# A change to a kernel

A Trainium2 kernel in Tile. Each change is traced through the code before it is run; then its result is given, and at the end why.

## The inputs

From the reference program:

~~~python
D_MODEL = 1024
BATCH = 1
SEQ = 1024
DEPTH = 1
MEM_LEN = 256
RET_HEADS = 8
RET_DK = 64
RET_DV = 64
RET_CHUNK = 128
RET_WIDTH = RET_HEADS * RET_DV
RET_THETA_BASE = 10000.0
DIFF_HEADS = 4
DIFF_DQK = 64
DIFF_DV = 2 * DIFF_DQK
DIFF_WIDTH = DIFF_HEADS * DIFF_DV
Q_BLOCK = 128
MIX_WIDTH = RET_WIDTH + DIFF_WIDTH
RET_QK_COLS = RET_HEADS * RET_DK
DIFF_QK_COLS = DIFF_HEADS * 2 * DIFF_DQK
IN_SIZES = (RET_QK_COLS, RET_QK_COLS, RET_WIDTH, RET_WIDTH, DIFF_QK_COLS, DIFF_QK_COLS, DIFF_WIDTH)
IN_COLS = 2 * RET_QK_COLS + 2 * RET_WIDTH + 2 * DIFF_QK_COLS + DIFF_WIDTH
XATTN_HEADS = 4
XATTN_DH = D_MODEL // XATTN_HEADS
FFN_HIDDEN = -(-(8 * D_MODEL) // (3 * 256)) * 256
EPS = 1e-6
kernel_name = "hymba_retention_diffattn_memxattn_swiglu"
_drawn_inputs = setup_inputs
def setup_inputs(seed: int = 0) -> dict:
    key = jax.random.key(seed)
    ks = jax.random.split(key, 24)
    f32 = jnp.float32
    def w(k, shape, fan_in):
        return jax.random.normal(k, shape, f32) * (fan_in ** -0.5)
    def gain(k, shape):
        return 1.0 + 0.02 * jax.random.normal(k, shape, f32)
    L = DEPTH
    return {
        "x": jax.random.normal(ks[0], (BATCH, SEQ, D_MODEL), f32),
        "mem": jax.random.normal(ks[1], (BATCH, MEM_LEN, D_MODEL), f32),
        "norm_mix": gain(ks[2], (L, D_MODEL)),
        "w_in": w(ks[3], (L, D_MODEL, IN_COLS), D_MODEL),
        "diff_q_gain": gain(ks[4], (L, DIFF_DQK)),
        "diff_k_gain": gain(ks[5], (L, DIFF_DQK)),
        "diff_lambda": 0.1 * jax.random.normal(ks[6], (L, 4, DIFF_DQK), f32),
        "diff_subln": gain(ks[7], (L, DIFF_DV)),
        "group_scale": gain(ks[8], (L, MIX_WIDTH)),
        "w_out": w(ks[9], (L, MIX_WIDTH, D_MODEL), MIX_WIDTH),
        "norm_x": gain(ks[10], (L, D_MODEL)),
        "norm_mem": gain(ks[11], (L, D_MODEL)),
        "xq": w(ks[12], (L, D_MODEL, D_MODEL), D_MODEL),
        "xkv": w(ks[13], (L, D_MODEL, 2 * D_MODEL), D_MODEL),
        "xq_gain": gain(ks[14], (L, XATTN_DH)),
        "xk_gain": gain(ks[15], (L, XATTN_DH)),
        "xo": w(ks[16], (L, D_MODEL, D_MODEL), D_MODEL),
        "norm_ffn": gain(ks[17], (L, D_MODEL)),
        "w_gate": w(ks[18], (L, D_MODEL, FFN_HIDDEN), D_MODEL),
        "w_up": w(ks[19], (L, D_MODEL, FFN_HIDDEN), D_MODEL),
        "w_down": w(ks[20], (L, FFN_HIDDEN, D_MODEL), FFN_HIDDEN),
    }
def setup_inputs(seed=0):
    import zlib
    import numpy as np
    out = dict(_drawn_inputs(seed))
    spreads = {}
    factors = {'diff_q_gain': 6.183,
     'diff_k_gain': 5.316,
     'diff_subln': 5.216,
     'group_scale': 4.805,
     'norm_x': 8.0,
     'norm_mem': 8.0,
     'xq_gain': 8.0,
     'xk_gain': 8.0,
     'norm_ffn': 13.698}
    for name, (base, spread) in spreads.items():
        noise = np.random.default_rng([zlib.crc32(name.encode()), seed]).standard_normal(out[name].shape)
        drawn = base * np.exp(spread * noise) if base else spread * noise
        out[name] = __import__('jax').numpy.asarray(drawn.astype(out[name].dtype))
    for name, factor in factors.items():
        out[name] = (out[name] * factor).astype(out[name].dtype)
    return out
~~~

## The kernel

This version passes the check below.

~~~python
from contextlib import ExitStack
import numpy as np
import concourse.bacc as bacc
import concourse.bass as bass
import concourse.tile as tile
from concourse import bass_utils, mybir
F32 = mybir.dt.float32
F32R = mybir.dt.float32r
I32 = mybir.dt.int32
AF = mybir.ActivationFunctionType
ALU = mybir.AluOpType
AX = mybir.AxisListType
P = 128
S = 1024
D = 1024
NT = 8
KB = 8
M = 256
HID = 2816
NH = HID // P
EPS = 1e-6
MAGIC = 0x5F3759DF
FFN_CHUNKS = [4, 4, 4, 4, 4, 2]
G_MIX, G_MEM, G_GS, G_SUB, G_DQ, G_DK, G_XQ, G_XK = 0, 8, 16, 24, 25, 26, 27, 29
NG = 31
U_RET, U_DIF, U_OUT, U_KV, U_XQ, U_XO, U_GU, U_DN = 0, 16, 28, 36, 52, 60, 68, 112
NU = 134
NW, NST, NT4, NH1, NH5, LEAD = 11, 3, 6, 12, 8, 4
TC = {}
PIN = True
AT_R = (0, 2, 3, 5)
AT_D = (0, 2, 3)
def body(ctx, tc, a, out):
    nc = tc.nc
    ve, sc, gp, sp = nc.vector, nc.scalar, nc.gpsimd, nc.sync
    class pe:
        @staticmethod
        def matmul(*args, **kw):
            return tc.keep_in_program_order(nc.tensor.matmul(*args, **kw))
        @staticmethod
        def transpose(*args, **kw):
            return tc.keep_in_program_order(nc.tensor.transpose(*args, **kw))
    cp = ctx.enter_context(tc.tile_pool(name="const", bufs=1))
    big = ctx.enter_context(tc.tile_pool(name="big", bufs=2))
    stp = ctx.enter_context(tc.tile_pool(name="stp", bufs=NST))
    up = ctx.enter_context(tc.tile_pool(name="up", bufs=NW))
    kvp = ctx.enter_context(tc.tile_pool(name="kvp", bufs=2))
    tp4 = ctx.enter_context(tc.tile_pool(name="tp4", bufs=NT4))
    sm = ctx.enter_context(tc.tile_pool(name="sm", bufs=2))
    drp = ctx.enter_context(tc.tile_pool(name="drp", bufs=1, space=bass.MemoryType.DRAM))
    ps_mm = ctx.enter_context(tc.tile_pool(name="ps_mm", bufs=2, space=bass.MemoryType.PSUM))
    ps_s = ctx.enter_context(tc.tile_pool(name="ps_s", bufs=2, space=bass.MemoryType.PSUM))
    ps_ms = ctx.enter_context(tc.tile_pool(name="ps_ms", bufs=2, space=bass.MemoryType.PSUM))
    def t4(name, dt=F32):
        return tp4.tile([P, 1024], dt, tag="t4", name=name)
    def kv8(name, dt=F32):
        return kvp.tile([P, 2, 1024], dt, tag="kv", name=name)
    def mm(name):
        return ps_mm.tile([P, 512], F32, tag="mm", name=name)
    def ms(name):
        return ps_ms.tile([P, 512], F32, tag="ms", name=name)
    def s2(name):
        return ps_s.tile([P, 1024], F32, tag="S", name=name)
    def small(n, tag, name):
        return sm.tile([P, n], F32, tag=tag, name=name)
    def bc(ap, n):
        return ap.unsqueeze(2).broadcast_to([ap.shape[0], ap.shape[1], n])
    def low(eng, dst, src, hi):
        eng.tensor_tensor(out=dst, in0=src, in1=hi.bitcast(F32), op=ALU.subtract)
    def raw(name):
        return stp.tile([P, 1024], F32, tag="st", name=name)
    def unit(i, name, eng=None, pool=None, heng=None, stage=raw, pin=False):
        st = stage(f"st_{name}")
        sp.dma_start(st, a["w"][i])
        hi, lo = ((pool or up).tile([P, 1024], F32R, tag="w", name=f"u{x}_{name}") for x in "hl")
        if heng is None:
            c = sc.copy(hi, st)
            if pin:
                tc.keep_in_program_order(c)
        else:
            heng.tensor_copy(hi, st)
        low(eng or gp, lo, st, hi)
        return hi, lo
    def mm3(ps, pairs, start=True, stop=True):
        n = len(pairs)
        for i, ((lh, ll), (rh, rl)) in enumerate(pairs):
            pe.matmul(ps, lh, rh, start=start and i == 0, stop=False)
            pe.matmul(ps, lh, rl, start=False, stop=False)
            pe.matmul(ps, ll, rh, start=False, stop=stop and i == n - 1)
    def mmf(ps, pairs):
        n = len(pairs)
        for i, (l, r) in enumerate(pairs):
            pe.matmul(ps, l, r, start=i == 0, stop=i == n - 1)
    def rsqrt(ss, n, mean, name):
        xh = small(32, "rs_x", f"rx_{name}")[:, :n]
        y = small(32, "rs_y", f"ry_{name}")[:, :n]
        w = small(32, "rs_w", f"rw_{name}")[:, :n]
        ve.tensor_scalar(out=xh, in0=ss, scalar1=-0.5 * mean, scalar2=-0.5 * EPS, op0=ALU.mult, op1=ALU.add)
        ve.tensor_scalar(out=ss, in0=ss, scalar1=mean, scalar2=EPS, op0=ALU.mult, op1=ALU.add)
        ve.tensor_scalar(out=y.bitcast(I32), in0=ss.bitcast(I32), scalar1=1, scalar2=None,
                         op0=ALU.logical_shift_right)
        ve.tensor_scalar(out=y.bitcast(I32), in0=y.bitcast(I32), scalar1=-1, scalar2=MAGIC,
                         op0=ALU.mult, op1=ALU.add)
        for it in range(3):
            if n == 1:
                ve.scalar_tensor_tensor(out=w, in0=y, scalar=xh, in1=y, op0=ALU.mult, op1=ALU.mult)
            else:
                ve.tensor_tensor(out=w, in0=y, in1=y, op=ALU.mult)
                ve.tensor_tensor(out=w, in0=w, in1=xh, op=ALU.mult)
            dst = ss if it == 2 else y
            ve.scalar_tensor_tensor(out=dst, in0=w, scalar=1.5, in1=y, op0=ALU.add, op1=ALU.mult)
    def halves(name):
        return [big.tile([P, KB, 2, 512], F32R, tag="A", name=f"{name}{h}") for h in range(2)]
    def tok(hv, k, t):
        ap = hv[t // 4]
        o = (t % 4) * P
        return ap[:, k, 0, o:o + P], ap[:, k, 1, o:o + P]
    p1 = ExitStack()
    c1 = p1.enter_context(tc.tile_pool(name="c1", bufs=1))
    h1p = p1.enter_context(tc.tile_pool(name="h1p", bufs=NH1))
    h5p = p1.enter_context(tc.tile_pool(name="h5p", bufs=NH5))
    uqp = p1.enter_context(tc.tile_pool(name="uqp", bufs=2))
    t4p = p1.enter_context(tc.tile_pool(name="t4p", bufs=3))
    def h1(name, dt=F32):
        return h1p.tile([P, 256], dt, tag="h1", name=name)
    def t4b(name):
        return t4p.tile([P, 1024], F32, tag="t4b", name=name)
    def h5(name):
        return h5p.tile([P, P], F32, tag="h5", name=name)
    def const(pool, name, shape, eng=gp):
        t = pool.tile(list(shape), F32, tag=name, name=name)
        eng.dma_start(t, a[name])
        return t
    gains = const(cp, "gains", (P, NG), eng=sc)
    lam_t = c1.tile([P, 384], F32, tag="lam", name="lam_t")
    lamv = lam_t[:, 0:256].rearrange("p (a d) -> p a d", a=4)
    sc.dma_start(lamv, a["lamv"])
    xT = halves("xT")
    order = [("d", 0), ("r", 0), ("d", 1), ("r", 1), ("d", 2), ("r", 2), ("d", 3), ("r", 3)]
    def load_part(kind, g, i):
        if kind == "r":
            return unit(U_RET + 4 * g + i, f"r{g}_{i}", eng=gp, pin=PIN)
        return unit(U_DIF + 3 * g + i, f"d{g}_{i}", pool=uqp if i == 0 else up, pin=PIN)
    xst, xnt = {}, {}
    def load_xT(q, j, stage):
        st = stage(f"xs{q}_{j}")
        xst[q, j] = st.rearrange("p (k t) -> p k t", k=4)
        sp.dma_start(xst[q, j], a["xT"][:, 4 * j:4 * j + 4, 256 * q:256 * q + 256])
        if q:
            g = bc(gains[:, G_MIX + 4 * j:G_MIX + 4 * j + 4], 256)
            tc.keep_in_program_order(gp.tensor_tensor(out=xst[q, j], in0=xst[q, j], in1=g, op=ALU.mult))
    def load_x(t, stage):
        xnt[t] = stage(f"x_{t}")
        sp.dma_start(xnt[t], a["x"][t])
    def split_x(q, j):
        s3 = xst.pop((q, j))
        hv, o = xT[q // 2], 256 * (q % 2)
        if q:
            hi, lo = (hv[:, 4 * j:4 * j + 4, x, o:o + 256] for x in range(2))
            sc.copy(hi, s3)
            low(ve, lo, s3, hi)
            return
        for i in range(4):
            k = 4 * j + i
            g = gains[:, G_MIX + k:G_MIX + k + 1]
            sc.activation(hv[:, k, 0, o:o + 256], s3[:, i], AF.Copy, scale=g)
            ve.scalar_tensor_tensor(out=hv[:, k, 1, o:o + 256], in0=s3[:, i], scalar=g,
                                    in1=hv[:, k, 0, o:o + 256].bitcast(F32), op0=ALU.mult, op1=ALU.subtract)
    rstd = cp.tile([P, NT], F32, tag="rstd", name="rstd")
    rstd2 = cp.tile([P, NT], F32, tag="rstd2", name="rstd2")
    def token_norm(q):
        for t in (2 * q, 2 * q + 1):
            xt = xnt.pop(t)
            sc.activation(xt, xt, AF.Square, accum_out=rstd[:, t:t + 1])
        sl = rstd[:, 2 * q:2 * q + 2]
        with tc.high_priority():
            rsqrt(sl, 2, 1.0 / D, f"x{q}")
        ve.tensor_tensor(out=rstd2[:, 2 * q:2 * q + 2], in0=sl, in1=sl, op=ALU.mult)
    w0 = [unit(U_DIF, "d0_0", eng=ve, pool=uqp)]
    for j in range(2):
        load_xT(0, j, raw)
        split_x(0, j)
    w0 += [unit(U_DIF + i, f"d0_{i}", eng=ve, heng=ve, stage=t4) for i in (1, 2)]
    ones = const(cp, "ones", (P, 3))
    ident = const(cp, "ident", (P, P))
    tab = const(c1, "tab", (P, NT, 2, 32))
    causal = const(c1, "causal", (P, P))
    zeta = const(c1, "zeta", (P, 8))
    load_xT(1, 0, t4)
    load_xT(1, 1, t4)
    for t in range(2):
        load_x(t, t4)
    load_xT(2, 0, raw)
    load_xT(2, 1, raw)
    load_x(2, raw)
    load_x(3, t4)
    load_xT(3, 0, t4)
    load_xT(3, 1, t4)
    for t in range(4, 8):
        load_x(t, t4 if t < 7 else raw)
    gx = cp.tile([P, 11], F32, tag="gx", name="gx")
    ve.tensor_scalar(out=gx[:, 0:4], in0=gains[:, G_GS:G_GS + 4], scalar1=0.5, scalar2=None, op0=ALU.mult)
    ve.tensor_scalar(out=gx[:, 4:8], in0=gains[:, G_GS + 4:G_GS + 8], scalar1=gains[:, G_SUB:G_SUB + 1],
                     scalar2=0.8, op0=ALU.mult, op1=ALU.mult)
    ve.tensor_scalar(out=gx[:, 8:9], in0=gains[:, G_DK:G_DK + 1], scalar1=0.125, scalar2=None, op0=ALU.mult)
    ve.tensor_scalar(out=gx[:, 9:11], in0=gains[:, G_XK:G_XK + 2], scalar1=1.0 / 16, scalar2=None, op0=ALU.mult)
    ve.tensor_tensor(out=gx[:, 9:11], in0=gx[:, 9:11], in1=gains[:, G_XQ:G_XQ + 2], op=ALU.mult)
    Rs = []
    for i in range(2):
        r = c1.tile([P, P], F32, tag=f"R{i}", name=f"R{i}")
        gp.memset(r, 0.0)
        Rs.append(r)
    mix_d = drp.tile([KB, P, S], F32, tag="mix", name="mix_d")
    mixT = [None, None]
    def to_mix(om, kb, gain):
        mx = []
        def half(h, last):
            pt = ms(f"mt_{kb}_{h}")
            for t in range(4):
                pe.transpose(pt[:, t * P:t * P + P], om[:, (4 * h + t) * P:(4 * h + t + 1) * P], ident)
            if last:
                sc.activation(mixT[h][:, kb, 0, :], pt, AF.Copy, scale=gain)
                ve.scalar_tensor_tensor(out=mixT[h][:, kb, 1, :], in0=pt, scalar=gain,
                                        in1=mixT[h][:, kb, 0, :].bitcast(F32), op0=ALU.mult, op1=ALU.subtract)
                return
            if h == 0:
                mx.append(t4(f"mx{kb}"))
            sc.activation(mx[0][:, 512 * h:512 * h + 512], pt, AF.Copy, scale=gain)
            if h == 1:
                sp.dma_start(mix_d[kb], mx[0])
        return [lambda last: half(0, last), lambda last: half(1, last)]
    log_g = np.log1p(-(2.0 ** (-5.0 - np.arange(8))))
    pend2, pend3 = [], []
    def cols(u, k, n, o=0, w=None):
        kk = 1024 // n
        b = n * (k % kk) + o
        w = n if w is None else w
        hi, lo = u[k // kk]
        return hi[:, b:b + w], lo[:, b:b + w]
    class Ret:
        def __init__(self, g, w):
            self.g, self.w = g, w
            self.msk = c1.tile([P, 2, P], F32, tag="msk", bufs=2, name=f"msk{g}")
            gp.dma_start(self.msk, a["msk"][:, g])
            self.xi = c1.tile([P, P], F32, tag="xi", bufs=2, name=f"xi{g}")
            gp.dma_start(self.xi, a["xi"][:, g])
            self.o, self.rg = t4b(f"ro{g}"), t4b(f"rg{g}")
            self.st = {}
        def gemm(self, t, i):
            if i == 0:
                self.ps = mm(f"g_r{self.g}_{t}")
            g, ps = self.g, self.ps
            mm3(ps, [(tok(xT, k, t), cols(self.w, k, 512)) for k in (2 * i, 2 * i + 1)], start=i == 0, stop=i == 3)
            if i < 3:
                return
            A, B, qk, v = (h1(f"r{x}{g}_{t}") for x in "ABqv")
            v = v[:, 0:P]
            self.st[t] = qk, v
            r32 = lambda ap: ap.rearrange("p (a b) -> p a b", b=32)
            src = r32(ps[:, 0:256])
            cosb = tab[:, t, 0:1, :].broadcast_to([P, 8, 32])
            sinb = tab[:, t, 1:2, :].broadcast_to([P, 8, 32])
            A, B, dst = r32(A), r32(B), r32(qk)
            ve.tensor_tensor(out=A, in0=src, in1=cosb, op=ALU.mult)
            ve.tensor_tensor(out=B, in0=src, in1=sinb, op=ALU.mult)
            gp.tensor_tensor(out=dst[:, 0::2, :], in0=A[:, 0::2, :], in1=B[:, 1::2, :], op=ALU.subtract)
            gp.tensor_tensor(out=dst[:, 1::2, :], in0=A[:, 1::2, :], in1=B[:, 0::2, :], op=ALU.add)
            sc.activation(v, ps[:, 256:384], AF.Copy, scale=rstd[:, t:t + 1])
            sc.activation(self.rg[:, t * P:t * P + P], ps[:, 384:512], AF.Copy, scale=rstd[:, t:t + 1])
        def e1(self, n):
            pass
        e3 = e1
        def m1(self, n):
            qk, v = self.st[n]
            nm = f"{self.g}_{n}"
            tp = ms(f"rt{nm}")
            pe.transpose(tp[:, 0:128], qk[:, 0:128], ident)
            pe.transpose(tp[:, 128:256], qk[:, 128:256], ident)
            self.qT, self.kT = h5(f"rqT{nm}"), h5(f"rkT{nm}")
            ve.tensor_tensor(out=self.qT, in0=tp[:, 0:128], in1=self.xi, op=ALU.mult)
            sc.copy(self.kT, tp[:, 128:256])
            if n < NT - 1:
                self.kz = h5(f"rkz{nm}")
                gp.tensor_tensor(out=self.kz.rearrange("p (h d) -> p h d", h=2),
                                 in0=qk[:, 128:256].rearrange("p (h d) -> p h d", h=2),
                                 in1=bc(zeta[:, 2 * self.g:2 * self.g + 2], 64), op=ALU.mult)
            pend2.append(lambda: self.m2(n))
            pend3.append(lambda: self.m3(n))
        def m2(self, n):
            nm = f"{self.g}_{n}"
            qk, v = self.st[n]
            self.sk = sk = s2(f"rsk{nm}")
            for h in range(2):
                q = slice(64 * h, 64 * h + 64)
                pe.matmul(sk[:, 512 * h:512 * h + P], self.kT[q, :], self.qT[q, :], start=True, stop=True)
            if n < NT - 1:
                pe.matmul(sk[:, 128:256], self.kz, v, start=True, stop=True)
            self.scm = h1(f"rsc{nm}").rearrange("p (h c) -> p h c", h=2)
            ve.tensor_tensor(out=self.scm, in0=sk.rearrange("p (h c) -> p h c", h=2)[:, :, 0:P], in1=self.msk,
                             op=ALU.mult)
        def m3(self, n):
            g = self.g
            qk, v = self.st.pop(n)
            sk = self.sk
            ops = ms(f"rop{g}_{n}")
            if n > 0:
                pe.matmul(ops[:, 0:128], self.qT, Rs[(n - 1) % 2], start=True, stop=False)
            for h in range(2):
                pe.matmul(ops[:, 64 * h:64 * h + 64], self.scm[:, h, :], v[:, 64 * h:64 * h + 64],
                          start=n == 0, stop=n == 0 or h == 1)
            if n < NT - 1:
                for h in range(2):
                    q = slice(64 * h, 64 * h + 64)
                    dst = Rs[n % 2][q, q]
                    kv = sk[q, 128 + 64 * h:192 + 64 * h]
                    if n == 0:
                        ve.tensor_copy(dst, kv)
                    else:
                        ve.scalar_tensor_tensor(out=dst, in0=Rs[(n - 1) % 2][q, q],
                                                scalar=float(np.exp(log_g[2 * g + h] * P)),
                                                in1=kv, op0=ALU.mult, op1=ALU.add)
            sc.copy(self.o[:, n * P:n * P + P], ops[:, 0:128])
            if n == NT - 1:
                self.finish()
        def finish(self):
            g, o, rg = self.g, self.o, self.rg
            ss = small(16, "ss16", f"rss{g}")
            p64 = lambda ap: ap.rearrange("p (a d) -> p a d", d=64)
            sqs = []
            def f0(last):
                sqs.append(t4(f"rsq{g}"))
                sc.activation(sqs[0], o, AF.Square)
                ve.tensor_reduce(out=ss, in_=p64(sqs[0]), axis=AX.X, op=ALU.add)
            def f1(last):
                sc.activation(sqs[0], rg, AF.Tanh, scale=0.5)
                rsqrt(ss, 16, 1.0 / 64, f"r{g}")
            def f2(last):
                ve.scalar_tensor_tensor(out=rg, in0=sqs[0], scalar=1.0, in1=rg, op0=ALU.add, op1=ALU.mult)
                gp.tensor_tensor(out=rg, in0=rg, in1=o, op=ALU.mult)
            def f3(last):
                ve.tensor_tensor(out=p64(o), in0=p64(rg), in1=bc(ss, 64), op=ALU.mult)
            fins.extend([f0, f1, f2, f3] + to_mix(o, g, gx[:, g:g + 1]))
    class Diff:
        def __init__(self, g, w):
            self.g, self.w = g, w
            self.kT = kv8(f"dkT{g}", F32R)
            self.kv = kvp.tile([P, NT, 2 * P], F32, tag="kv", name=f"dkv{g}")
            self.o = t4b(f"do{g}")
            self.q, self.ks, self.ss = {}, {}, {}
        def qgemm(self, p, i):
            w, g = self.w, self.g
            nm = f"{g}_{p}"
            if i == 0:
                self.psq = mm(f"q{nm}")
            ps = self.psq
            hv, o = xT[p // 2], 256 * (p % 2)
            mm3(ps[:, 0:256], [(cols(w[:1], k, 128), (hv[:, k, 0, o:o + 256], hv[:, k, 1, o:o + 256]))
                               for k in range(4 * i, 4 * i + 4)], start=i == 0, stop=i == 1)
            if i == 0:
                return
            gq = gains[:, G_DQ:G_DQ + 1]
            qh, ql, sq = h1(f"dqh{nm}", F32R), h1(f"dql{nm}", F32R), h1(f"dqs{nm}")
            sc.activation(qh, ps[:, 0:256], AF.Copy, scale=gq)
            sc.activation(sq, ps[:, 0:256], AF.Square)
            ve.scalar_tensor_tensor(out=ql, in0=ps[:, 0:256], scalar=gq, in1=qh.bitcast(F32),
                                    op0=ALU.mult, op1=ALU.subtract)
            self.q[p] = qh, ql, sq
        def kvgemm(self, t, k0, k1):
            if k0 == 0:
                self.ps = mm(f"kv{self.g}_{t}")
            mm3(self.ps[:, 0:256], [(tok(xT, k, t), cols(self.w[1:], k, 256)) for k in range(k0, k1)],
                start=k0 == 0, stop=k1 == KB)
        def gemm(self, t, i):
            if t % 2 == 0:
                if i < 2:
                    self.qgemm(t // 2, i)
                    return
                k0, k1 = 4 * (i - 2), 4 * (i - 1)
            else:
                k0, k1 = 2 * i, 2 * i + 2
            self.kvgemm(t, k0, k1)
            if i == 3:
                sc.copy(self.kv[:, t, :], self.ps[:, 0:256])
                self.ks[t] = self.kv[:, t, 0:P]
        def e1(self, t):
            g = self.g
            nm = f"{g}_{t}"
            kn = self.ks[t]
            sp_ = ms(f"dss{nm}")
            pe.matmul(sp_[:, 0:2], self.q[t // 2][2][:, (t % 2) * P:(t % 2) * P + P], ones[:, 0:2],
                      start=True, stop=True)
            ss = sm.tile([P, 4], F32, tag="dss", bufs=6, name=f"dsm{nm}")
            self.ss[t] = ss
            sk = h5(f"dks{nm}")
            sc.activation(sk, kn, AF.Square)
            p64 = lambda ap: ap.rearrange("p (a d) -> p a d", d=64)
            ve.tensor_reduce(out=ss[:, 0:2], in_=p64(sk), axis=AX.X, op=ALU.add)
            ve.tensor_copy(ss[:, 2:4], sp_[:, 0:2])
            ve.tensor_scalar(out=ss, in0=ss, scalar1=rstd2[:, t:t + 1], scalar2=None, op0=ALU.mult)
            rsqrt(ss, 4, 1.0 / 64, f"d{nm}")
            ve.tensor_scalar(out=ss, in0=ss, scalar1=rstd[:, t:t + 1], scalar2=None, op0=ALU.mult)
            ve.tensor_tensor(out=p64(kn), in0=p64(kn), in1=bc(ss[:, 0:2], 64), op=ALU.mult)
            v = self.kv[:, t, P:2 * P]
            gp.tensor_scalar(out=v, in0=v, scalar1=rstd[:, t:t + 1], scalar2=None, op0=ALU.mult)
        def e3(self, t):
            tp = ms(f"dkt{self.g}_{t}")
            pe.transpose(tp[:, 0:P], self.ks.pop(t), ident)
            dst = slice(P * t, P * t + P)
            gk = gx[:, 8:9]
            sc.activation(self.kT[:, 0, dst], tp[:, 0:P], AF.Copy, scale=gk)
            ve.scalar_tensor_tensor(out=self.kT[:, 1, dst], in0=tp[:, 0:P], scalar=gk,
                                    in1=self.kT[:, 0, dst].bitcast(F32), op0=ALU.mult, op1=ALU.subtract)
        def m1(self, i):
            g = self.g
            qh, ql, _ = self.q[i // 2]
            n = (i + 1) * P
            nm = f"{g}_{i}"
            e = i % 2
            rq = self.ss[i][:, 2:4]
            nmx, Z, rz, cf = (sm.tile([P, 2], F32, tag=x, bufs=3, name=f"{x}{nm}") for x in ("nmx", "Z", "rz", "cf"))
            pp = []
            for m in range(2):
                s = s2(f"s{nm}_{m}")
                q = slice(64 * m, 64 * m + 64)
                lq = (qh[q, e * P:e * P + P], ql[q, e * P:e * P + P])
                for c0 in range(0, n, 512):
                    c1_ = min(n, c0 + 512)
                    mm3(s[:, c0:c1_], [(lq, (self.kT[q, 0, c0:c1_], self.kT[q, 1, c0:c1_]))])
                ve.tensor_tensor(out=s[:, n - P:n], in0=s[:, n - P:n], in1=causal, op=ALU.add)
                ve.tensor_reduce(out=nmx[:, m:m + 1], in_=s[:, :n], axis=AX.X, op=ALU.max, negate=True)
                ve.tensor_tensor(out=nmx[:, m:m + 1], in0=nmx[:, m:m + 1], in1=rq[:, m:m + 1], op=ALU.mult)
                pt = t4(f"p{nm}_{m}")
                sc.activation(pt[:, :n], s[:, :n], AF.Exp, bias=nmx[:, m:m + 1], scale=rq[:, m:m + 1],
                              accum_out=Z[:, m:m + 1])
                pp.append(pt)
            ve.reciprocal(rz, Z)
            ve.scalar_tensor_tensor(out=cf[:, 0:1], in0=Z[:, 0:1], scalar=neglam, in1=rz[:, 1:2],
                                    op0=ALU.mult, op1=ALU.mult)
            p0, p1_ = pp
            ve.scalar_tensor_tensor(out=p0[:, :n], in0=p1_[:, :n], scalar=cf[:, 0:1], in1=p0[:, :n],
                                    op0=ALU.mult, op1=ALU.add)
            late2.append(lambda: self.m2(i, p0))
            late3.append(lambda: self.m3(i, rz))
        def m2(self, i, p0):
            nm = f"{self.g}_{i}"
            self.aT = t4(f"aT{nm}")
            for b in range(0, i + 1, 4):
                tp = ms(f"pt{nm}_{b}")
                nb = min(4, i + 1 - b)
                for j in range(nb):
                    pe.transpose(tp[:, j * P:j * P + P], p0[:, (b + j) * P:(b + j + 1) * P], ident)
                dst = self.aT[:, b * P:(b + nb) * P]
                if (b // 4 + i) % 2:
                    sc.copy(dst, tp[:, :nb * P])
                else:
                    ve.tensor_copy(dst, tp[:, :nb * P])
        def m3(self, i, rz):
            av = ms(f"av{self.g}_{i}")
            mmf(av[:, :P], [(self.aT[:, j * P:j * P + P], self.kv[:, j, P:2 * P]) for j in range(i + 1)])
            sc.activation(self.o[:, i * P:i * P + P], av[:, :P], AF.Copy, scale=rz[:, 0:1])
            if i == NT - 1:
                self.finish()
        def finish(self):
            g, o = self.g, self.o
            ss = small(16, "ss16", f"doss{g}")[:, :8]
            def f0(last):
                sq = t4(f"dosq{g}")
                sc.activation(sq, o, AF.Square)
                ve.tensor_reduce(out=ss, in_=sq.rearrange("p (a d) -> p a d", d=P), axis=AX.X, op=ALU.add)
            def f1(last):
                rsqrt(ss, 8, 1.0 / P, f"do{g}")
            def f2(last):
                o3 = o.rearrange("p (a d) -> p a d", d=P)
                ve.tensor_tensor(out=o3, in0=o3, in1=bc(ss, P), op=ALU.mult)
            fins.extend([f0, f1, f2] + to_mix(o, 4 + g, gx[:, 4 + g:5 + g]))
    class Mem:
        def __init__(self):
            self.h, self.l = ([t4(f"memT{x}{i}", F32R) for i in range(2)] for x in "hl")
            for j in range(2):
                st = raw(f"memTs{j}")
                sp.dma_start(st, a["memT"][:, 4 * j:4 * j + 4, :].rearrange("p k t -> p (k t)"))
                for i in range(4):
                    k = 4 * j + i
                    gm = gains[:, G_MEM + k:G_MEM + k + 1]
                    sl = slice(256 * i, 256 * i + 256)
                    sc.activation(self.h[j][:, sl], st[:, sl], AF.Copy, scale=gm)
                    ve.scalar_tensor_tensor(out=self.l[j][:, sl], in0=st[:, sl], scalar=gm,
                                            in1=self.h[j][:, sl].bitcast(F32), op0=ALU.mult, op1=ALU.subtract)
            self.rm = cp.tile([P, 2], F32, tag="rm", name="rm")
            for t in range(2):
                mt = t4(f"mem{t}")
                sp.dma_start(mt, a["mem"][t])
                sc.activation(mt, mt, AF.Square, accum_out=self.rm[:, t:t + 1])
            rsqrt(self.rm, 2, 1.0 / D, "m")
            self.kn = kv8("kn")
            self.vx = kv8("vx")
            self.ssk = small(8, "ssk", "ssk")
            self.u = {}
        def load(self, c):
            if c < 8:
                self.u[c] = [unit(U_KV + 2 * c + i, f"kv{c}_{i}", eng=ve if i else gp) for i in range(2)]
        def gemm(self, c, i):
            t, h = divmod(i, 2)
            if i == 0:
                self.load(c + 2)
            if h == 0:
                self.ps = mm(f"xkv_{c}_{t}")
            ps = self.ps
            b = lambda k: slice(256 * (k % 4) + t * P, 256 * (k % 4) + t * P + P)
            mm3(ps[:, 0:256], [((self.h[k // 4][:, b(k)], self.l[k // 4][:, b(k)]), cols(self.u[c], k, 256))
                               for k in range(4 * h, 4 * h + 4)], start=h == 0, stop=h == 1)
            if h == 0:
                return
            dst = (self.kn if c < 4 else self.vx)[:, t, 256 * (c % 4):256 * (c % 4) + 256]
            sc.activation(dst, ps[:, 0:256], AF.Copy, scale=self.rm[:, t:t + 1])
            if c < 4:
                sq = h1(f"ksq{c}_{t}")
                sc.activation(sq, dst, AF.Square, accum_out=self.ssk[:, 4 * t + c:4 * t + c + 1])
            if t == 0:
                return
            load_mix(c)
            if c == 3:
                rsqrt(self.ssk, 8, 1.0 / 256, "kx")
                for j in range(2):
                    k3 = self.kn[:, j].rearrange("p (h d) -> p h d", d=256)
                    ve.tensor_tensor(out=k3, in0=k3, in1=bc(self.ssk[:, 4 * j:4 * j + 4], 256), op=ALU.mult)
    fins, late2, late3 = [], [], []
    objs, ws = {}, {0: w0}
    mem = None
    def item(n):
        if n >= 64:
            return mem, n - 64
        gi = n // NT
        if gi not in objs:
            kind, g = order[gi]
            objs[gi] = (Ret if kind == "r" else Diff)(g, ws[gi])
        return objs[gi], n % NT
    def call(name, n):
        if 0 <= n < 64:
            o, t = item(n)
            getattr(o, name)(t)
    def gemm(n, parts=range(4)):
        for i in parts:
            o, t = item(n)
            if i == 0 and NT <= n < 56:
                gi = n // NT + 1
                kind = order[gi][0]
                at = AT_R if kind == "r" else AT_D
                if t in at:
                    j = at.index(t)
                    if True:
                        ws.setdefault(gi, []).append(load_part(*order[gi], j))
            o.gemm(t, i)
    kord = [g + (4 if kind == "d" else 0) for kind, g in order]
    def load_mix(i):
        if i >= len(kord) - 1:
            return
        kb = kord[i]
        st = raw(f"mixs{kb}")
        sp.dma_start(st, mix_d[kb])
        for h in range(2):
            sl = slice(512 * h, 512 * h + 512)
            sc.copy(mixT[h][:, kb, 0, :], st[:, sl])
            low(ve, mixT[h][:, kb, 1, :], st[:, sl], mixT[h][:, kb, 0, :])
    def run_fin(last=False):
        if fins:
            fins.pop(0)(last)
    def drain(lst):
        todo = list(lst)
        lst.clear()
        for f in todo:
            f()
    gemm(0, (0, 1))
    token_norm(0)
    gemm(0, (2, 3))
    split_x(1, 0)
    gemm(1, (0, 1))
    call("e1", 0)
    gemm(1, (2, 3))
    split_x(1, 1)
    gemm(2, (0, 1))
    call("e1", 1)
    token_norm(1)
    split_x(2, 0)
    gemm(2, (2, 3))
    split_x(2, 1)
    lp = lam_t[:, 256:384].rearrange("p (a d) -> p a d", a=2)
    lsum = small(2, "lsum", "lsum")
    neglam = cp.tile([P, 1], F32, tag="neglam", name="neglam")
    tc.keep_in_program_order(ve.tensor_tensor(out=lp, in0=lamv[:, 0::2, :], in1=lamv[:, 1::2, :], op=ALU.mult))
    ve.tensor_reduce(out=lsum, in_=lp, axis=AX.X, op=ALU.add)
    sc.activation(lsum, lsum, AF.Exp)
    ve.tensor_tensor(out=neglam, in0=lsum[:, 1:2], in1=lsum[:, 0:1], op=ALU.subtract)
    ve.tensor_scalar(out=neglam, in0=neglam, scalar1=-0.2, scalar2=None, op0=ALU.add)
    gemm(3)
    token_norm(2)
    split_x(3, 0)
    for n in range(64):
        if n + LEAD == 64:
            mixT[:] = halves("mix")
        if n == 60:
            mem = Mem()
            mem.load(0)
            mem.load(1)
        pend2[:], pend3[:] = late2, late3
        late2.clear()
        late3.clear()
        if n:
            call("m1", n)
        gemm(n + LEAD, (0,))
        call("e1", n + LEAD - (1 if n else 2))
        gemm(n + LEAD, (1,))
        if n == 0:
            call("e3", 0)
        call("e3", n + LEAD - (2 if n else 3))
        if n == 0:
            call("m1", n)
            split_x(3, 1)
            call("e1", 3)
            token_norm(3)
            gp.tensor_tensor(out=tab.rearrange("p t a b -> p t (a b)"), in0=tab.rearrange("p t a b -> p t (a b)"),
                             in1=bc(rstd, 64), op=ALU.mult)
            ws[1] = [load_part(*order[1], i) for i in range(4)]
        drain(pend2)
        gemm(n + LEAD, (2,))
        run_fin()
        gemm(n + LEAD, (3,))
        drain(pend3)
        if n == 0:
            call("e3", 2)
    while len(fins) > 2:
        run_fin(True)
    for n in range(64 + LEAD, 72):
        gemm(n)
        if n > 64 + LEAD:
            run_fin(True)
    kn, vx = mem.kn, mem.vx
    p1.close()
    bp = ctx.enter_context(tc.tile_pool(name="bp", bufs=1))
    xr = bp.tile([P, NT, D], F32, tag="B", name="xr")
    xnp = ctx.enter_context(tc.tile_pool(name="xnp", bufs=2))
    hfp = ctx.enter_context(tc.tile_pool(name="hfp", bufs=2))
    def add_res(t, c, ps):
        sl = xr[:, t, 512 * c:512 * c + 512]
        ve.tensor_tensor(out=sl, in0=ps, in1=sl, op=ALU.add)
    def xnp_tile(name):
        return xnp.tile([P, 1024], F32, tag="xn", name=name)
    def normed(dst, t, grow, name, pool=None):
        r = small(1, "rn", f"r_{name}")
        xn = (pool or xnp_tile)(f"xn_{name}")
        sc.activation(xn, xr[:, t, :], AF.Square, accum_out=r)
        rsqrt(r, 1, 1.0 / D, name)
        ve.scalar_tensor_tensor(out=xn, in0=xr[:, t, :], scalar=r, in1=grow, op0=ALU.mult, op1=ALU.mult)
        def fin(pool=None):
            hv, o = dst[t // 4], (t % 4) * P
            n = KB if pool is None else KB // 2
            for k0 in range(0, KB, n):
                pt = (pool or s2)(f"tr_{name}_{k0}")
                for k in range(n):
                    pe.transpose(pt[:, k * P:k * P + P], xn[:, (k0 + k) * P:(k0 + k + 1) * P], ident)
                p3 = pt.rearrange("p (k t) -> p k t", t=P)
                ks = slice(k0, k0 + n)
                sc.copy(hv[:, ks, 0, o:o + P], p3)
                low(ve, hv[:, ks, 1, o:o + P], p3, hv[:, ks, 0, o:o + P])
        return fin
    def gain_row(name):
        g = t4(name)
        sp.dma_start(g, a[name])
        return g
    grow = gain_row("g_x")
    hT = [None, None]
    mend = []
    def put(dst, name, t):
        if t % 4 == 0:
            dst[t // 4] = big.tile([P, KB, 2, 512], F32R, tag="A", name=f"{name}{t // 4}")
    for c in range(2):
        u = [unit(U_OUT + 4 * c + i, f"wo{c}_{i}", eng=ve if i % 2 else gp) for i in range(4)]
        for t in range(NT):
            ps = mm(f"wo_{c}_{t}")
            mm3(ps, [(tok(mixT, k, t), cols(u, k, 512)) for k in kord])
            xt = t4(f"xres_{c}_{t}")[:, 0:512]
            sp.dma_start(xt, a["x"][t][:, 512 * c:512 * c + 512])
            ve.tensor_tensor(out=xr[:, t, 512 * c:512 * c + 512], in0=ps, in1=xt, op=ALU.add)
            if c == 0:
                continue
            put(hT, "hT", t)
            mend.append(normed(hT, t, grow, f"x{t}", pool=t4 if t % 2 else None))
            if t == 3:
                mend.pop(0)(ms)
                mend.pop(0)(ms)
            elif t in (4, 5):
                mend.pop(0)(ms)
    h3 = [None, None]
    hd = {}
    def head(h):
        uq = [unit(U_XQ + 2 * h + i, f"xq{h}_{i}") for i in range(2)]
        uo = [unit(U_XO + 2 * h + i, f"xo{h}_{i}") for i in range(2)]
        vh = tp4.tile([P, 2, 2, 256], F32R, tag="t4", name=f"xv{h}")
        vsl = vx[:, :, 256 * h:256 * h + 256]
        sc.copy(vh[:, :, 0, :], vsl)
        low(gp, vh[:, :, 1, :], vsl, vh[:, :, 0, :])
        hd[h] = [uq, uo, vh, None]
    def head_k(h):
        kT = tp4.tile([P, 2, 2, 256], F32R, tag="t4", name=f"xkT{h}")
        tp = ms(f"xkt{h}")
        for i in range(2):
            for t in range(2):
                pe.transpose(tp[:, i * 256 + t * P:i * 256 + t * P + P],
                             kn[:, t, 256 * h + i * P:256 * h + i * P + P], ident)
        for i in range(2):
            gk = gx[:, 9 + i:10 + i]
            sc.activation(kT[:, i, 0, :], tp[:, i * 256:i * 256 + 256], AF.Copy, scale=gk)
            ve.scalar_tensor_tensor(out=kT[:, i, 1, :], in0=tp[:, i * 256:i * 256 + 256], scalar=gk,
                                    in1=kT[:, i, 0, :].bitcast(F32), op0=ALU.mult, op1=ALU.subtract)
        hd[h][3] = kT
    def two(ap):
        return ap.rearrange("p (i t) -> p i t", i=2)
    def part2(name, src):
        t = tp4.tile([P, 2, 2, 256], F32R, tag="t4", name=name)
        sc.copy(t[:, :, 0, :], src)
        low(ve, t[:, :, 1, :], src, t[:, :, 0, :])
        return t
    st = {}
    def xG(n):
        h, p = divmod(n, 4)
        if p == 0:
            head(h)
        uq = hd[h][0]
        hv, o = hT[p // 2], 256 * (p % 2)
        ps = s2(f"xq{n}")[:, 0:512]
        for i in range(2):
            mm3(ps[:, 256 * i:256 * i + 256],
                [(cols(uq, k, 256, i * P, P), (hv[:, k, 0, o:o + 256], hv[:, k, 1, o:o + 256])) for k in range(KB)])
        sq = hfp.tile([P, 512], F32, tag="xsq", bufs=1, name=f"xsq{n}")
        qT = part2(f"xqT{n}", two(ps))
        sc.activation(sq, ps, AF.Square)
        ve.tensor_tensor(out=sq[:, 0:256], in0=sq[:, 0:256], in1=sq[:, 256:512], op=ALU.add)
        st[n] = [qT, sq]
    def xR(n):
        qT, sq = st[n]
        sp_ = ms(f"xss{n}")
        for e in range(2):
            pe.matmul(sp_[:, e:e + 1], sq[:, e * P:e * P + P], ones[:, 2:3], start=True, stop=True)
        rq = small(2, "rq", f"rq{n}")
        ve.tensor_copy(rq, sp_[:, 0:2])
        rsqrt(rq, 2, 1.0 / 256, f"q{n}")
        st[n] = [qT, rq]
    def xS(n):
        h, p = divmod(n, 4)
        qT, rq = st[n]
        kT = hd[h][3]
        s = s2(f"xs{n}")
        for e in range(2):
            mm3(s[:, 256 * e:256 * e + 256],
                [((qT[:, i, 0, e * P:e * P + P], qT[:, i, 1, e * P:e * P + P]), (kT[:, i, 0, :], kT[:, i, 1, :]))
                 for i in range(2)])
        nmx, Z = small(2, "xnm", f"xm{n}"), small(2, "xZ", f"xZ{n}")
        ve.tensor_reduce(out=nmx, in_=two(s[:, 0:512]), axis=AX.X, op=ALU.max, negate=True)
        ve.tensor_tensor(out=nmx, in0=nmx, in1=rq, op=ALU.mult)
        pr = hfp.tile([P, 512], F32, tag="xp", bufs=1, name=f"xp{n}")
        for e in range(2):
            sc.activation(pr[:, 256 * e:256 * e + 256], s[:, 256 * e:256 * e + 256], AF.Exp,
                          bias=nmx[:, e:e + 1], scale=rq[:, e:e + 1], accum_out=Z[:, e:e + 1])
        ve.reciprocal(Z, Z)
        ve.tensor_tensor(out=two(pr), in0=two(pr), in1=bc(Z, 256), op=ALU.mult)
        st[n] = pr
    def xT_(n):
        pr = st[n]
        tp = ms(f"xpt{n}")
        for mt in range(2):
            for e in range(2):
                pe.transpose(tp[:, 256 * mt + e * P:256 * mt + e * P + P],
                             pr[:, 256 * e + mt * P:256 * e + mt * P + P], ident)
        st[n] = part2(f"xpT{n}", two(tp))
    def xO(n):
        pT, vh = st[n], hd[n // 4][2]
        ot = ms(f"xot{n}")
        for i in range(2):
            mm3(ot[:, 256 * i:256 * i + 256],
                [((vh[:, mt, 0, i * P:i * P + P], vh[:, mt, 1, i * P:i * P + P]), (pT[:, mt, 0, :], pT[:, mt, 1, :]))
                 for mt in range(2)])
        st[n] = part2(f"xoT{n}", two(ot))
    def xX(n, parts=range(4)):
        h, p = divmod(n, 4)
        oT, uo = st[n], hd[h][1]
        for e, c in [divmod(i, 2) for i in parts]:
            t = 2 * p + e
            ps = mm(f"xo{n}_{e}_{c}")
            mm3(ps, [((oT[:, i, 0, e * P:e * P + P], oT[:, i, 1, e * P:e * P + P]),
                      cols(uo[i:i + 1], 0, 1024, 512 * c, 512)) for i in range(2)])
            add_res(t, c, ps)
            if h == 3 and c == 1:
                put(h3, "h3T", t)
                mend.append(normed(h3, t, hd["g"], f"f{t}"))
    mend.pop(0)(mm)
    xG(0)
    mend.pop(0)(mm)
    head_k(0)
    xR(0)
    mend.pop(0)(mm)
    for n in range(15):
        old = list(mend)
        mend.clear()
        xS(n)
        xG(n + 1)
        if n == 11:
            hd["g"] = gain_row("g_ffn")
        xT_(n)
        if n == 0:
            old[0](mm)
        else:
            for i in range(2):
                if old:
                    old[i]()
                xX(n - 1, (2 * i,))
                if i:
                    xR(n + 1)
                xX(n - 1, (2 * i + 1,))
        if n == 0:
            xR(n + 1)
        if n % 4 == 3:
            head_k(n // 4 + 1)
        xO(n)
    xS(15)
    xX(14, (0, 1))
    mend.pop(0)()
    xX(14, (2, 3))
    xT_(15)
    mend.pop(0)()
    j0 = 0
    for ci, cn in enumerate(FFN_CHUNKS):
        gts, ugs = [None] * cn, {}
        def gate_up(jj, h, mid={}):
            j = j0 + jj
            if h == 0:
                ugs[jj] = [unit(U_GU + 2 * j + i, f"gu{j}_{i}") for i in range(2)]
                if jj < 2:
                    kvt = kv8(f"gT{j}", F32R)
                    gts[jj] = (kvt[:, 0], kvt[:, 1])
                else:
                    gts[jj] = (t4(f"gTh{j}", F32R), t4(f"gTl{j}", F32R))
            ug, gt = ugs[jj], gts[jj]
            ps = s2(f"gu{j}_{h}")
            for i in range(4):
                if i in mid:
                    mid[i]()
                ks = range(4 * (i % 2), 4 * (i % 2) + 4)
                mm3(ps[:, 512 * (i // 2):512 * (i // 2) + 512],
                    [(cols(ug[i // 2:i // 2 + 1], k, P), (h3[h][:, k, 0, :], h3[h][:, k, 1, :])) for k in ks],
                    start=i % 2 == 0, stop=i % 2 == 1)
            sl = t4(f"sl{j}_{h}")[:, 0:512]
            hs = slice(512 * h, 512 * h + 512)
            sc.activation(sl, ps[:, 0:512], AF.Silu)
            ve.tensor_tensor(out=sl, in0=ps[:, 512:1024], in1=sl, op=ALU.mult)
            sc.copy(gt[0][:, hs], sl)
            low(gp, gt[1][:, hs], sl, gt[0][:, hs])
        if ci == 0:
            gate_up(0, 0, {2: lambda: xO(15)})
            for i in range(2):
                mend.pop(0)(mm)
                xX(15, (2 * i, 2 * i + 1))
            gate_up(1, 0, {2: lambda: mend.pop(0)(mm), 3: lambda: mend.pop(0)(mm)})
            gate_up(0, 1)
            gate_up(1, 1)
        for jj in range(0 if ci else 2, cn):
            gate_up(jj, 0)
            gate_up(jj, 1)
        wd = [unit(U_DN + j0 + i, f"dn{j0 + i}") for i in range(cn)]
        for t in range(NT):
            for c in range(2):
                ps = mm(f"dn{ci}_{t}_{c}")
                mm3(ps, [((gts[i][0][:, t * P:t * P + P], gts[i][1][:, t * P:t * P + P]),
                          cols(wd[i:i + 1], 0, 1024, 512 * c, 512))
                         for i in range(cn)])
                add_res(t, c, ps)
                if ci == len(FFN_CHUNKS) - 1:
                    sp.dma_start(out[t][:, 512 * c:512 * c + 512], xr[:, t, 512 * c:512 * c + 512])
        j0 += cn
def consts():
    f = np.float32
    half = 32
    inv = f(1.0) / (f(10000.0) ** np.linspace(0.0, 1.0, half, dtype=f))
    ang = np.arange(S, dtype=f)[:, None] * inv.astype(f)[None, :]
    tab = np.stack([np.cos(ang.astype(np.float64)), np.sin(ang.astype(np.float64))], axis=1)
    tab = tab.reshape(NT, P, 2, half).transpose(1, 0, 2, 3)
    log_g = np.log1p(-(2.0 ** (-5.0 - np.arange(8))))
    i = np.arange(P)
    xi = np.exp(log_g[:, None] * (i + 1.0))
    xi = np.repeat(xi.reshape(4, 2, 1, P), 64, axis=2).reshape(4, P, P).transpose(1, 0, 2)
    zeta = (np.exp(log_g[:, None] * (127.0 - i)) / 8).T
    msk = np.where(i[None, :, None] <= i[None, None, :], np.exp(-log_g[:, None, None] * (i[None, :, None] + 1.0)), 0.0) / 8
    msk = msk.reshape(4, 2, P, P).transpose(2, 0, 1, 3)
    causal = np.where(i[None, :] <= i[:, None], 0.0, -1e30)
    ones = np.stack([i < 64, i >= 64, i >= 0], axis=1)
    r = {"tab": tab, "xi": xi, "zeta": zeta, "msk": msk, "ident": np.eye(P), "causal": causal, "ones": ones}
    return {k: np.ascontiguousarray(v, dtype=f) for k, v in r.items()}
def layout(x, mem, norm_mix, w_in, diff_q_gain, diff_k_gain, diff_lambda, diff_subln, group_scale, w_out,
           norm_x, norm_mem, xq, xkv, xq_gain, xk_gain, xo, norm_ffn, w_gate, w_up, w_down):
    r = consts()
    x = x[0]
    mem = mem[0]
    r["x"] = x.reshape(NT, P, D)
    r["xT"] = x.T.reshape(KB, P, S).transpose(1, 0, 2)
    r["mem"] = mem.reshape(2, P, D)
    r["memT"] = mem.T.reshape(KB, P, M).transpose(1, 0, 2)
    w = w_in[0]
    cut = lambda o, c, i: w[:, o + c * i:o + c * i + c]
    def units(m):
        n = m.shape[1]
        kk = 1024 // n
        return m.reshape(KB // kk, kk, P, n).transpose(0, 2, 1, 3).reshape(KB // kk, P, 1024)
    u = []
    for g in range(4):
        u.append(units(np.concatenate([cut(512 * s, 128, g) for s in range(4)], axis=1)))
    for g in range(4):
        u.append(units(cut(2048, 128, g)))
        u.append(units(np.concatenate([cut(2560, 128, g), cut(3072, 128, g)], axis=1)))
    for c in range(2):
        u.append(units(w_out[0][:, 512 * c:512 * c + 512]))
    for c in range(8):
        u.append(units(xkv[0][:, 256 * c:256 * c + 256]))
    for c in range(4):
        u.append(units(xq[0][:, 256 * c:256 * c + 256]))
    u.append(xo[0].reshape(KB, P, D))
    for j in range(NH):
        for m in (w_gate[0], w_up[0]):
            u.append(units(m[:, j * P:j * P + P]))
    u.append(w_down[0].reshape(NH, P, D))
    r["w"] = np.concatenate(u)
    assert r["w"].shape == (NU, P, 1024)
    col = lambda v: v.reshape(-1, P).T
    dup = lambda v: np.concatenate([v, v])[:, None]
    r["gains"] = np.concatenate([col(norm_mix[0]), col(norm_mem[0]), col(group_scale[0]), col(diff_subln[0]),
                                 dup(diff_q_gain[0]), dup(diff_k_gain[0]), col(xq_gain[0]), col(xk_gain[0])], axis=1)
    r["g_x"] = np.broadcast_to(norm_x[0], (P, D))
    r["g_ffn"] = np.broadcast_to(norm_ffn[0], (P, D))
    r["lamv"] = np.broadcast_to(diff_lambda[0][None], (P, 4, 64))
    return {k: np.ascontiguousarray(v) for k, v in r.items()}
def build(arrays):
    nc = bacc.Bacc("TRN2", target_bir_lowering=False, num_devices=1)
    aps = {k: nc.dram_tensor(f"in_{k}_dram", v.shape, mybir.dt.from_np(v.dtype), kind="ExternalInput").ap()
           for k, v in arrays.items()}
    out = nc.dram_tensor("out_0_dram", (NT, P, D), F32, kind="ExternalOutput").ap()
    with tile.TileContext(nc, **TC) as tc:
        with ExitStack() as ctx:
            body(ctx, tc, aps, out)
    return nc
def kernel(**inputs):
    arrays = layout(**{k: np.asarray(v) for k, v in inputs.items()})
    nc = build(arrays)
    if not nc.is_finalized():
        nc.finalize()
    feed = {f"in_{k}_dram": v for k, v in arrays.items()}
    r = bass_utils.run_bass_kernel_spmd(nc, [feed], core_ids=[0])
    return r.results[0]["out_0_dram"].reshape(1, S, D)
~~~

## The check

Each version is built for the chip and then run in the instruction-level simulator with its race detector on. The run must end, and the outputs must be finite and agree with the reference within bounds. A version can fail by a data race, a semaphore race, a deadlock, NaN or inf, wrong values, a read of memory that it has not written, or a refusal by the build. The simulator fills memory that was never written with NaN and refuses most reads of bytes that still belong to an earlier tile. Tile gives a tile its slot at its first write; tiles of one tag take their slots in the order in which the code first writes them, while other ready work may be reordered; a deadlock over slots is found when the kernel is built. The race detector takes semaphore waits and drains, with what follows from them, as order. Queue order serves between TensorE's matmuls and transposes, except in the row-tile case below; on another engine it does not order a compute instruction's write after an earlier compute instruction's read, whatever the distance. It also counts as data races, when nothing orders them, two engines on one PSUM bank and 32-partition quadrant, reads included; two matmuls from different row tiles of one tiling mode into one bank and quadrant; and two Pool instructions in which different Q7 cores both read or both write the same 16 partitions, the cores being counted from each operand's start partition. A wait on an engine's compute instruction covers its earlier compute instructions. Most reads of SBUF or PSUM bytes last written under another tensor's name are refused, padding included.

## Change 1, to the kernel above

~~~diff
--- before.py
+++ after.py
@@ -419,13 +419,16 @@
             rq = self.ss[i][:, 2:4]
             nmx, Z, rz, cf = (sm.tile([P, 2], F32, tag=x, bufs=3, name=f"{x}{nm}") for x in ("nmx", "Z", "rz", "cf"))
             pp = []
+            ss_ = [s2(f"s{nm}_{m}") for m in range(2)]
+            for c0 in range(0, n, 512):
+                c1_ = min(n, c0 + 512)
+                for j in range(3):
+                    for m in range(2):
+                        q = slice(64 * m, 64 * m + 64)
+                        pe.matmul(ss_[m][:, c0:c1_], (qh, qh, ql)[j][q, e * P:e * P + P],
+                                  self.kT[q, (0, 1, 0)[j], c0:c1_], start=j == 0, stop=j == 2)
             for m in range(2):
-                s = s2(f"s{nm}_{m}")
-                q = slice(64 * m, 64 * m + 64)
-                lq = (qh[q, e * P:e * P + P], ql[q, e * P:e * P + P])
-                for c0 in range(0, n, 512):
-                    c1_ = min(n, c0 + 512)
-                    mm3(s[:, c0:c1_], [(lq, (self.kT[q, 0, c0:c1_], self.kT[q, 1, c0:c1_]))])
+                s = ss_[m]
                 ve.tensor_tensor(out=s[:, n - P:n], in0=s[:, n - P:n], in1=causal, op=ALU.add)
                 ve.tensor_reduce(out=nmx[:, m:m + 1], in_=s[:, :n], axis=AX.X, op=ALU.max, negate=True)
                 ve.tensor_tensor(out=nmx[:, m:m + 1], in0=nmx[:, m:m + 1], in1=rq[:, m:m + 1], op=ALU.mult)
@@ -498,7 +501,7 @@
             self.u = {}
         def load(self, c):
             if c < 8:
-                self.u[c] = [unit(U_KV + 2 * c + i, f"kv{c}_{i}", eng=ve if i else gp) for i in range(2)]
+                self.u[c] = [unit(U_KV + 2 * c + i, f"kv{c}_{i}", eng=ve if i else gp, pin=c < 1) for i in range(2)]
         def gemm(self, c, i):
             t, h = divmod(i, 2)
             if i == 0:
@@ -612,7 +615,8 @@
         gemm(n + LEAD, (1,))
         if n == 0:
             call("e3", 0)
-        call("e3", n + LEAD - (2 if n else 3))
+        if n == 0:
+            call("e3", 1)
         if n == 0:
             call("m1", n)
             split_x(3, 1)
@@ -626,13 +630,12 @@
         run_fin()
         gemm(n + LEAD, (3,))
         drain(pend3)
-        if n == 0:
-            call("e3", 2)
+        call("e3", n + LEAD - 2)
     while len(fins) > 2:
         run_fin(True)
     for n in range(64 + LEAD, 72):
         gemm(n)
-        if n > 64 + LEAD:
+        if n > 65 + LEAD:
             run_fin(True)
     kn, vx = mem.kn, mem.vx
     p1.close()
@@ -685,10 +688,7 @@
                 continue
             put(hT, "hT", t)
             mend.append(normed(hT, t, grow, f"x{t}", pool=t4 if t % 2 else None))
-            if t == 3:
-                mend.pop(0)(ms)
-                mend.pop(0)(ms)
-            elif t in (4, 5):
+            if t in (3, 4, 5, 6):
                 mend.pop(0)(ms)
     h3 = [None, None]
     hd = {}
@@ -796,8 +796,8 @@
     xG(0)
     mend.pop(0)(mm)
     head_k(0)
+    mend.pop(0)(mm)
     xR(0)
-    mend.pop(0)(mm)
     for n in range(15):
         old = list(mend)
         mend.clear()
@@ -816,11 +816,11 @@
                 if i:
                     xR(n + 1)
                 xX(n - 1, (2 * i + 1,))
-        if n == 0:
-            xR(n + 1)
         if n % 4 == 3:
             head_k(n // 4 + 1)
         xO(n)
+        if n == 0:
+            xR(n + 1)
     xS(15)
     xX(14, (0, 1))
     mend.pop(0)()
~~~

### Trace

1. The hunks, in order:
   - `Diff.m1` takes both score tiles `ss_` up front and alternates the matmuls of m=0 (partitions 0–63) and m=1 (64–127). It touches tag "S" in `ps_s`.
   - `Mem.load` passes `pin=c < 1`, so the two hi-copies of unit group 0 on ScalarE keep program order.
   - The `e3` calls move. Step 0 keeps e3(0) and e3(1) mid-step, and every step ends with `call("e3", n + LEAD - 2)`. This touches `ms` tiles and `self.kT`.
   - In the tail loop `run_fin(True)` starts at n=70 instead of n=69.
   - In the w_out phase the `mend` pops move from t=3,3,4,5 to t=3,4,5,6. This touches tags "xn", "t4" and "A".
   - One `mend.pop` moves ahead of `xR(0)`, and `xR(1)` moves behind `xO(0)`.

2. Operands of the new matmuls. The removed `mm3` gave (hi,hi), (hi,lo), (lo,hi). The new code gives `(qh, qh, ql)[j]` with `kT[q, (0, 1, 0)[j]]`: j=0 qh·kT0, j=1 qh·kT1, j=2 ql·kT0. The terms and flags are the same (`start=j == 0, stop=j == 2`). Operands still start at partition 0 or 64, both legal row starts. For i=7, n=1024, c0 is 0 then 512, each chunk one 2 KiB bank. For i=4, n=640, the second chunk is 512:640. Both chunks lie inside the [P,1024] tile.

3. Do two row tiles now meet in one bank? PSUM holds `mm` 2 banks, `S` 2 slots × 4 KiB = 4 banks, `ms` 2 banks: 8 in all. `ss_[0]` and `ss_[1]` are both live, so they hold different slots, hence banks {a,a+1} and {b,b+1}. Row tile 0 writes only the first pair and row tile 64 only the second. The Trainium skill's PSUM page makes the hazard one bank and quadrant, and no bank is shared here. The same page's zero region is one bank × the quadrants written, so the `start` of m=1 cannot clear bits of m=0's open group. Within one tile all three terms come from one row tile.

4. Can VectorE collide with TensorE? `ve.tensor_tensor(out=s[:, n - P:n]...)` on `ss_[0]` may run while PE fills `ss_[1]`; those are other banks. VectorE and ScalarE inside one tile are chained by data: add, max, `nmx`, Exp. Reuse of a slot by the next step waits for its Exp, which itself followed the earlier matmuls. So old-tenant and new-tenant row tiles are ordered through the readers, not through queue order.

5. Can holding both S slots deadlock? The only other S user in this phase is `Ret.m2`'s `sk`. `Ret.m1` fills `pend2` and `pend3`, and both are drained in the same step, so `sk`'s last readers (`scm` and the `kv` update in `m3`) stand before the next step's `m1`. At n=16, the first trip after a Ret group, step 15's `sk` has its readers already written. In step n+1, `ss_[0]` waits for step n's Exp, which needs nothing later. `Diff.m2` and `m3` use `ms` only. There is no cycle.

6. Pinned copies at n=60. Each copy needs a "st" slot (3) and "w" slots (11). Ret 3 holds 8 "w" tiles, last read by gemm(63) at n=59, and three are free; the fourth tile of load(0) waits on reads that precede it in code. The "st" slots of `memTs0` and `memTs1` are freed by splits written before. Earlier pinned ScalarE copies are all earlier loads. Program order alone satisfies every dependency, so a pin cannot close a cycle here.

7. Does `m1` ever read `kT` before `e3` wrote it? Step 0: e3(0) and e3(1) stand before `m1(0)`, and e3(2) ends the step. Step 1: `m1(1)` reads columns up to 256, written by e3(0) and e3(1). Step 2 needs e3(2), done at step 0. In general `m1(n)` needs e3(n), at the end of step n-2. For a middle group, items 16–23: e3(16) at step 14, e3(17) at 15, `m1(16)` at 16. Last: e3(63) at step 61 is a Ret no-op, and steps 62 and 63 call 64 and 65, which `call` drops. Nothing is left out or run twice.

8. Does `e3` have its input? It pops `ks[t]`, set in `gemm` and normalised by `e1(t)`. e1(n+2) ran in step n-1 (or step 0: e1(2) before the end-of-step e3(2)). The `kv` slots of the preceding Diff group were last read by its `m3` one step after the group ends (step 8 for the first), while the next `kT` is first written at step 14. The `ms` tile of `e3` now follows that of `m3`, and its two readers are chained through `kT[:, 0, dst]`. Closed.

9. Tail `run_fin`. Ret 3's `finish` appends six entries at n=63; the `while` runs four and leaves both halves. They now run at n=70 and n=71, before `p1.close()` and before `mm3` over `kord`, whose last entry is kb 3. Both halves still run, so `mixT[:, 3]` is written in full.

10. w_out pops, c=1. `hT[0]` is first written by fin(0) at t=3, after the gemm of t=3, the last reader of `mixT[0]`; its "A" slot can then free. fin(1), fin(2), fin(3) follow at t=4,5,6. `hT[1]` is first written by fin(4) after the loop, once `mixT[1]` is done. The "xn" tag has two slots: x0 and x2, then x4 needs x0's release (fin(0), t=3), and x6 needs x2's (fin(2), t=5, before `normed(6)`). "t4": at t=5 grow, xres, xn3, xn5 make 4 of 6; xn1 left at t=4. Four closures remain, as before: three pops plus `old[0]`.

11. Cross-attention moves. `xG(0)` and `xG(1)` read tokens 0–3, done by t=6; `xG(2)` at n=1 reads tokens 4–5, popped before the loop. `xsq` has one buffer: sq0 is read by `xR(0)` before `xG(1)` writes sq1, and `xR(1)` reads sq1 at the end of n=0 before `xG(2)`. `xS(1)` finds `rq` in `st[1]`. `xO(0)` touches `st[0]` only, and its `ms` tile is read by `part2` before `xR(1)` needs one. No stale name and no slot cycle.

12. Weighing: no fault followed from any hunk. The riskiest new access is the alternating writes of two row tiles, closed by `ss_ = [s2(f"s{nm}_{m}") for m in range(2)]`, which puts them in disjoint bank pairs. The delayed `e3` comes next, closed by its two-step lead over `m1`. The residual risk lies in scheduling by the builder that the lines do not show. The forecast is a pass.

Verdict before the run: it passes the check (chance of passing: 91 in 100).

### Result

The version passed the check.

## Why change 1 passed

A near version produced NaN or inf:

~~~text
NonfiniteError: mix_d_202 has 131072 nan elements, 100%
~~~

From that version to this one:

~~~diff
--- before.py
+++ after.py
@@ -423,9 +423,9 @@
             for c0 in range(0, n, 512):
                 c1_ = min(n, c0 + 512)
-                for i in range(3):
+                for j in range(3):
                     for m in range(2):
                         q = slice(64 * m, 64 * m + 64)
-                        pe.matmul(ss_[m][:, c0:c1_], (qh, qh, ql)[i][q, e * P:e * P + P],
-                                  self.kT[q, (0, 1, 0)[i], c0:c1_], start=i == 0, stop=i == 2)
+                        pe.matmul(ss_[m][:, c0:c1_], (qh, qh, ql)[j][q, e * P:e * P + P],
+                                  self.kT[q, (0, 1, 0)[j], c0:c1_], start=j == 0, stop=j == 2)
             for m in range(2):
                 s = ss_[m]
~~~

The easiest place to break is the name of the new loop variable in `Diff.m1(self, i)`. The parameter `i` is used again after the loop, inside closures: `late2.append(lambda: self.m2(i, p0))` and `late3.append(lambda: self.m3(i, rz))`. `for j in range(3)` leaves `i` alone, so each block stores its own columns in `self.o`, and the call with `i == NT - 1` reaches `self.finish()`.

The near version wrote `for i in range(3)`, which leaves `i` at 2 for every block. `n`, `e`, `nm` and `rq` were computed earlier and stay right, but all eight deferred calls become `m3(2, rz)`. `if i == NT - 1` never holds, no Diff group appends its `to_mix` entries, and `mix_d[4]` to `mix_d[7]` are never written. The message counts 131072 elements, 128 × 1024, exactly one `mix_d[kb]` slab, all NaN. That fits `load_mix` reading `mix_d[4]`, the first in `kord`; the message does not name the instruction, so that read is likely. Why the earlier `m2(2, p0)` reads past the written columns were not reported first is not shown.

The rule is Python's: a `for` rebinds the function's local, and a lambda reads it when called. It comes from the code. In the kernel before the change, `mm3` kept its own `i`.

The trace in hindsight. The forecast was right. Steps 2 to 5 decided it for the `m1` hunk: same three terms, disjoint bank pairs, no slot cycle; step 7 did so for the moved `e3`. The gap is in step 2: it checked the terms chosen by `j` but never asked whether the new loop variable overwrites `i`, which `m2`, `m3` and `finish` need later. The pass settles the doubts over slot deadlocks from holding both "S" slots, the pinned copies at n=60 and the later `mend` pops, since those are found when the kernel is built; beyond them it settles nothing about the chip. Step 12 left builder scheduling open, and this run ended without trouble from it.

To carry over. When a loop is written inline into a function that later defers work through lambdas, check that its variable does not rebind a name those lambdas still read, here the block index `i`.
